# Reordering of the first token block's unit sequence, with matching shifts of the attention and statistics schedules and a different query sum-of-squares path

A Trainium2 kernel in Tile, reviewed for correctness before it was run.

## The reference

~~~python
import jax, jax.numpy as jnp
from jax import lax
import numpy as np
D_MODEL = 1024
BATCH = 1
SEQ = 2048
DEPTH = 1
CONV_WIDTH = D_MODEL
CONV_K = 3
N_Q_HEADS = 16
N_KV_HEADS = 4
HEAD_DIM = 64
ATTN_WIDTH = N_Q_HEADS * HEAD_DIM
KV_WIDTH = N_KV_HEADS * HEAD_DIM
WINDOW = 128
BLOCK = 128
N_BRANCHES = 2
EPS = 1e-6
NEG_INF = -1e30
IN_SIZES = (CONV_WIDTH, CONV_WIDTH, CONV_WIDTH, CONV_WIDTH,
            ATTN_WIDTH, KV_WIDTH, KV_WIDTH, ATTN_WIDTH,
            N_BRANCHES * D_MODEL)
IN_COLS = sum(IN_SIZES)
SPLIT_POINTS = tuple(int(c) for c in np.cumsum(IN_SIZES)[:-1])
kernel_name = "hybrid_shortconv_swa_sink_gated_block"
def rms_norm(x, g):
    xf = x.astype(jnp.float32)
    y = xf * lax.rsqrt(jnp.mean(xf * xf, axis=-1, keepdims=True) + EPS)
    return (y * g.astype(jnp.float32)).astype(x.dtype)
def causal_depthwise_conv(u, w):
    s = u.shape[1]
    up = jnp.pad(u, ((0, 0), (CONV_K - 1, 0), (0, 0)))
    y = up[:, 0:s] * w[0]
    for k in range(1, CONV_K):
        y = y + up[:, k:k + s] * w[k]
    return y
def sliding_window_attention(q, k, v, sinks):
    b, s = q.shape[0], q.shape[1]
    nb = s // BLOCK
    g = N_Q_HEADS // N_KV_HEADS
    qb = q.reshape(b, nb, BLOCK, N_KV_HEADS, g, HEAD_DIM)
    def band(t):
        tb = t.reshape(b, nb, BLOCK, N_KV_HEADS, HEAD_DIM)
        prev = jnp.pad(tb[:, :-1], ((0, 0), (1, 0), (0, 0), (0, 0), (0, 0)))
        return jnp.concatenate([prev, tb], axis=2)
    kb, vb = band(k), band(v)
    scale = HEAD_DIM ** -0.5
    scores = jnp.einsum('bnqhgd,bnkhd->bnhgqk', qb.astype(jnp.float32),
                        kb.astype(jnp.float32)) * scale
    blk = jnp.arange(nb)[:, None, None]
    q_pos = blk * BLOCK + jnp.arange(BLOCK)[None, :, None]
    k_pos = (blk - 1) * BLOCK + jnp.arange(2 * BLOCK)[None, None, :]
    diff = q_pos - k_pos
    valid = (diff >= 0) & (diff < WINDOW) & (k_pos >= 0)
    scores = jnp.where(valid[None, :, None, None], scores, NEG_INF)
    sink = sinks.astype(jnp.float32).reshape(N_KV_HEADS, g)[None, None, :, :, None, None]
    m = jnp.maximum(jnp.max(scores, axis=-1, keepdims=True), sink)
    p = jnp.exp(scores - m)
    p = p / (jnp.sum(p, axis=-1, keepdims=True) + jnp.exp(sink - m))
    out = jnp.einsum('bnhgqk,bnkhd->bnqhgd', p.astype(v.dtype), vb)
    return out.reshape(b, s, ATTN_WIDTH)
def hybrid_layer(x, norm_g, w_in, conv_w, q_norm_g, k_norm_g, sinks,
                 w_conv_out, w_attn_out, gate_b, w_out):
    b, s, _ = x.shape
    h = rms_norm(x, norm_g)
    u = jnp.einsum('bsd,dc->bsc', h, w_in)
    v_c, b_c, c_c, z_c, q, k, v, z_a, gate_logits = jnp.split(u, SPLIT_POINTS, axis=-1)
    y_c = b_c * causal_depthwise_conv(c_c * v_c, conv_w)
    y_c = y_c * jax.nn.silu(z_c)
    y_a = jnp.einsum('bsc,cd->bsd', y_c, w_conv_out)
    q = rms_norm(q.reshape(b, s, N_Q_HEADS, HEAD_DIM), q_norm_g)
    k = rms_norm(k.reshape(b, s, N_KV_HEADS, HEAD_DIM), k_norm_g)
    v = v.reshape(b, s, N_KV_HEADS, HEAD_DIM)
    o = sliding_window_attention(q, k, v, sinks) * jax.nn.silu(z_a)
    y_b = jnp.einsum('bsc,cd->bsd', o, w_attn_out)
    gates = jax.nn.sigmoid(gate_logits + gate_b)
    g_a, g_b = jnp.split(gates, N_BRANCHES, axis=-1)
    merged = g_a * y_a + g_b * y_b
    return x + jnp.einsum('bsd,de->bse', merged, w_out)
def setup_inputs(seed: int = 0) -> dict:
    key = jax.random.key(seed)
    ks = jax.random.split(key, 12)
    f32 = jnp.float32
    x = jax.random.normal(ks[0], (BATCH, SEQ, D_MODEL), f32)
    norm_g = 1.0 + 0.05 * jax.random.normal(ks[1], (DEPTH, D_MODEL), f32)
    w_in = jax.random.normal(ks[2], (DEPTH, D_MODEL, IN_COLS), f32) * D_MODEL ** -0.5
    conv_w = jax.random.normal(ks[3], (DEPTH, CONV_K, CONV_WIDTH), f32) * CONV_K ** -0.5
    q_norm_g = 1.0 + 0.05 * jax.random.normal(ks[4], (DEPTH, HEAD_DIM), f32)
    k_norm_g = 1.0 + 0.05 * jax.random.normal(ks[5], (DEPTH, HEAD_DIM), f32)
    sinks = 0.5 * jax.random.normal(ks[6], (DEPTH, N_Q_HEADS), f32)
    w_conv_out = jax.random.normal(ks[7], (DEPTH, CONV_WIDTH, D_MODEL), f32) * CONV_WIDTH ** -0.5
    w_attn_out = jax.random.normal(ks[8], (DEPTH, ATTN_WIDTH, D_MODEL), f32) * ATTN_WIDTH ** -0.5
    gate_b = 0.02 * jax.random.normal(ks[9], (DEPTH, N_BRANCHES * D_MODEL), f32)
    w_out = jax.random.normal(ks[10], (DEPTH, D_MODEL, D_MODEL), f32) * D_MODEL ** -0.5
    return {"x": x, "norm_g": norm_g, "w_in": w_in, "conv_w": conv_w,
            "q_norm_g": q_norm_g, "k_norm_g": k_norm_g, "sinks": sinks,
            "w_conv_out": w_conv_out, "w_attn_out": w_attn_out,
            "gate_b": gate_b, "w_out": w_out}
def reference(x, norm_g, w_in, conv_w, q_norm_g, k_norm_g, sinks,
              w_conv_out, w_attn_out, gate_b, w_out):
    for l in range(DEPTH):
        x = hybrid_layer(x, norm_g[l], w_in[l], conv_w[l], q_norm_g[l], k_norm_g[l],
                         sinks[l], w_conv_out[l], w_attn_out[l], gate_b[l], w_out[l])
    return x
_drawn_inputs = setup_inputs
def setup_inputs(seed=0):
    import zlib
    import numpy as np
    out = dict(_drawn_inputs(seed))
    spreads = {}
    factors = {'q_norm_g': 8.0, 'k_norm_g': 8.0, 'sinks': 200.0, 'gate_b': 8.0}
    for name, (base, spread) in spreads.items():
        noise = np.random.default_rng([zlib.crc32(name.encode()), seed]).standard_normal(out[name].shape)
        drawn = base * np.exp(spread * noise) if base else spread * noise
        out[name] = __import__('jax').numpy.asarray(drawn.astype(out[name].dtype))
    for name, factor in factors.items():
        out[name] = (out[name] * factor).astype(out[name].dtype)
    return out
~~~

## The kernel before

This version passed the check below.

Parts that the change does not touch are left out, as marked.

~~~python
from contextlib import ExitStack
import concourse.bass as bass
import concourse.tile as tile
from concourse import mybir
from concourse.masks import make_identity
from concourse._compat import with_exitstack
F32 = mybir.dt.float32
F32R = mybir.dt.float32r
I32 = mybir.dt.int32
AF = mybir.ActivationFunctionType
ALU = mybir.AluOpType
AX = mybir.AxisListType
P = 128
D = 1024
KC = D // P
T = 1024
H = 512
HB = H // P
NB = T // P
NH = 16
NKV = 4
G = NH // NKV
HD = 64
UC = 256
KP = KC // 2
EPS = 1e-6
NEG = -1e30
RSQRT_MAGIC = 0x5F3759DF
WARM = 10
Q_TWO = 0
WOVEN = 4
KV_BIG, W_FROM = 2, 8
W_LOADS = 0
KV_ORDER = 0
N_TAP, N_B = 3 * KC, 2 * KC
C_B, C_Q, C_K = N_TAP, N_TAP + N_B, N_TAP + N_B + 1
C_G = C_K + 1
C_S = C_G + KC
NC = C_S + NKV * 4
NC_WIDE = 96
COL_V, COL_B, COL_C, COL_Z = 0, 1024, 2048, 3072
COL_Q, COL_K, COL_VV, COL_ZA = 4096, 5120, 5376, 5632
COL_GA, COL_GB = 6656, 7680
COLS = {"q": COL_Q, "k": COL_K, "v": COL_VV, "b": COL_B, "ga": COL_GA, "gb": COL_GB, "z": COL_Z, "za": COL_ZA}
LH, UH = slice(0, HD), slice(HD, P)
QUADS = [slice(32 * k, 32 * k + 32) for k in range(4)]
TURN_WAIT = 3
V_, F_, B_, X_, L_, O_, S_ = 4, 2, 4, 9, 10, 13, 15
HALVES = (LH, UH)
FORMS = (1, 8, 5, 6, 2, 7, 3, 4)
Q_PARTS = [1, 4, 4, 0]
Q_SUMS = [8, 7, 6, 3]
ROOT = (1, 1, 1, 0)
BY_PE = [1, 1, 1, 0]
OP_X = [1, 1, 1, 6, 7, 7, 8, 11]
OP_P = [3, 2, 3, 4, 4, 4, 5, 6]
OP_L = [7, 8, 6, 6, 8, 7, 9, 7]
OP_R = [11, 13, 13, 14, 12, 14, 11, 14]
OP_F = [
    10, 15, 8, 12, 12, 18, 17, 19, 16, 16, 21, 22, 24, 22, 24, 24, 11, 15, 8, 11, 25, 23, 23, 25, 14,
    15, 19, 17, 29, 29, 29, 29]
OP_S = [15, 16, 16, 19, 21, 17, 23, 23, 20, 19, 22, 22, 27, 21, 23, 28]
OP_K = [11, 12, 18, 22, 8, 13, 20, 32, 15, 31, 26, 28, 39, 36]
SEQ0 = (
    "q0 q1 q2 q3 cv0 cv1 cv2 cv3 b0 cv4 cv5 b1 b2 cv6 cv7 b3 ga0 gb2 gb1 ga2 gb0 ga1 gb3 ga3 z0 "
    "z1 z2 z3 za0 za1 za2+za3 ya0+ya1 ya2+ya3 yb0+yb1 yb2+yb3")
SEQ1 = (
    "ga0+ga1 k q0 v q1 q2 cv0 q3 cv1 cv2 b0 cv3 ga3 b1 cv4 cv5 cv6 b2 cv7 gb1 b3 gb3 ga2 gb0 "
    "gb2 z0 z1 z2 z3 za0 za1 za2+za3 ya0+ya1 ya2+ya3 yb0+yb1 yb2+yb3")
STATS_AT = 115
ORDER = (1, 5, 6, 2, 7, 3, 4)
PAIR_PIECES = ((0, 0), (0, 1), (1, 0), (1, 1), (0, 2), (1, 2), (0, 3), (1, 3))
SUM_AT = {5: 0, 6: 1, 7: 2, 4: 3}
RAW_AT = {1: (0, 0), 2: (1, 0), 3: (1, 1)}
SET_AHEAD = 3
Z_AHEAD = 2
Y_AHEAD = 4
SET_STEP = 3
H_AT = (3, 15, 28, 80)
W_AT = [18, 30, 67, 84]
ADD_WAIT = 2
K_LOAD = 4
K_WAIT = 10
H_UP = 3
SUM_WAIT = 6
AT0 = [
    51, 56, 62, 66, 72, 78, 82, 87, 93, 99, 103, 108, 113, 119, 123, 127, 130, 135, 139, 142, 146, 149,
    153, 156, 160, 164, 167, 170, 174, 177, 181, 184]
AT1 = [
    41, 48, 56, 61, 67, 72, 75, 81, 84, 87, 90, 96, 99, 105, 109, 115, 119, 123, 126, 129, 132, 138,
    141, 144, 147, 150, 154, 157, 161, 164, 168, 174]
EVAC = {(0, 0): 3, (1, 1): 4, (0, 1): 5, (1, 0): 6}
@with_exitstack
def block_kernel(
    ctx: ExitStack,
    tc: tile.TileContext,
    x: bass.AP,
    xt: bass.AP,
    consts_in: bass.AP,
    wkv: bass.AP,
    w_in: bass.AP,
    w_conv_out: bass.AP,
    w_attn_out: bass.AP,
    w_out: bass.AP,
    out: bass.AP,
):
    nc = tc.nc
    S = x.shape[1]
    NT = S // T
    x2, out2, xt2, w_in2 = x[0], out[0], xt, w_in
    w_co, w_ao, w_o = w_conv_out, w_attn_out, w_out[0]
    consts = ctx.enter_context(tc.tile_pool(name="consts", bufs=1))
    oppool = ctx.enter_context(tc.tile_pool(name="oppool", bufs=28))
    wpool = ctx.enter_context(tc.tile_pool(name="wpool", bufs=8))
    rawpool = ctx.enter_context(tc.tile_pool(name="rawpool", bufs=4))
    big = ctx.enter_context(tc.tile_pool(name="big", bufs=19))
    upool = ctx.enter_context(tc.tile_pool(name="upool", bufs=2))
    small = ctx.enter_context(tc.tile_pool(name="small", bufs=12))
    ps_x = ctx.enter_context(tc.tile_pool(name="ps_x", bufs=2, space=bass.MemoryType.PSUM))
    ps_y = ctx.enter_context(tc.tile_pool(name="ps_y", bufs=1, space=bass.MemoryType.PSUM))
    ps_s = ctx.enter_context(tc.tile_pool(name="ps_s", bufs=1, space=bass.MemoryType.PSUM))
    ps_m = ctx.enter_context(tc.tile_pool(name="ps_m", bufs=3, space=bass.MemoryType.PSUM))
    dram = ctx.enter_context(tc.tile_pool(name="dram", bufs=1, space=bass.MemoryType.DRAM))
    def slot(shape, dt, name):
        return big.tile(shape, dt, tag="big", name=name)
    def optile(name, shape=(P, 2, H), dt=F32R):
        return oppool.tile(list(shape), dt, tag="op", name=name)
    def x_bank(name):
        return ps_x.tile([P, H], F32, tag="x", name=name)
    def mbank(name):
        return ps_m.tile([P, HB, P], F32, tag="m", name=name)
    ET = mybir.EngineType
    ctx.enter_context(tc.manual_schedule(
        engines={ET.PE, ET.Activation, ET.DVE, ET.Pool, ET.SP}))
    q2d = [[dram.tile([P, 2 * NB, 2, 2, HD], F32, name=f"q2d{t}_{j}") for j in range(NKV)]
           for t in range(NT)]
    kd = [dram.tile([NKV, P, 2, T], F32, name=f"kd{t}") for t in range(NT)]
    vd = dram.tile([NKV, HD, S // HD + 2, P], F32, name="vd")
    rkd = [None] + [dram.tile([NKV, 2 * NB, HD], F32, name=f"rkd{t}") for t in range(1, NT)]
    od = [dram.tile([KC, P, T], F32, name=f"od{t}") for t in range(NT)]
    ocd = [dram.tile([KC, P, T], F32, name=f"ocd{t}") for t in range(NT)]
    ycd = [dram.tile([KC, P, T], F32, name=f"ycd{t}") for t in range(NT)]
    hd = [None] + [dram.tile([KC, P, T], F32, name=f"hd{t}") for t in range(1, NT)]
    sd = {}
    for key in [(k, t) for t in range(NT) for k in "hca"][1:] + [("w", 0)]:
        sd[key] = dram.tile([4, KP, P, H], F32, name="sd" + "_".join(str(i) for i in key))
    yd = [dram.tile([KC, P, T], F32, name=f"yd{t}") for t in range(NT)]
    md = [dram.tile([KC, P, T], F32, name=f"md{t}") for t in range(NT)]
    gd = [[dram.tile([KC, P, T], F32, name=f"gd{t}_{i}") for i in range(2)] for t in range(NT)]
    def hs(q):
        return slice(q * H, (q + 1) * H)
    cols = consts.tile([P, NC_WIDE], F32, name="cols")[:, 0:NC]
# ... lines 153 to 156 left out
    seen = small.tile([P, 1], F32, tag="sx", bufs=3, name="seen")
    nc.scalar.activation(out=seen, in_=zf[:, 0:1], func=AF.Sqrt)
    ident = consts.tile([P, P], F32, name="ident")
# ... lines 160 to 167 left out
    mask_i = consts.tile([P, HD], I32, name="mask_i")
    for h in range(2):
        nc.gpsimd.tensor_copy(mask_i[HALVES[h]], mask_f[HALVES[h], h, :])
    negc = consts.tile([P, HD], F32, name="negc")
    nc.gpsimd.memset(negc, NEG)
    sink_r = cols[:, C_S:NC].rearrange("p (j h c) -> p j h c", h=2, c=2)
    nsink_r = consts.tile([P, NKV, 2, 2], F32, name="nsink_r")
    gqk = consts.tile([P, 1], F32, name="gqk")
    hbias = consts.tile([P, 2 * KC], F32, name="hbias")
# ... lines 177 to 179 left out
    def prep_cols():
# ... lines 181 to 183 left out
        nc.vector.tensor_scalar(
            out=hbias, in0=cols[:, C_B:C_Q], scalar1=0.5, scalar2=None, op0=ALU.mult)
        nc.vector.tensor_scalar(
            out=nsink_r, in0=sink_r, scalar1=-1.0, scalar2=None, op0=ALU.mult)
    def tap(i, c):
        return cols[:, i * KC + c : i * KC + c + 1]
    halo = consts.tile([P, KC, 2], F32, name="halo")
    class Woven:
        def __init__(self):
            self.steps, self.inside = [], False
        def one(self):
            if self.steps and not self.inside:
                self.inside = True
                self.steps.pop(0)()
# ... lines 198 to 218 left out
    def rsqrt(a, n, name, src, scale, then, root=False):
        r = small.tile([P, n], F32, tag="sm", name=f"{name}_r")
        t = small.tile([P, n], F32, tag="sm", name=f"{name}_t")
# ... lines 222 to 228 left out
        else:
            steps = [
                first,
                lambda: ts(out=t.bitcast(I32), in0=a.bitcast(I32), scalar1=1, scalar2=None,
                           op0=ALU.logical_shift_right),
                lambda: ts(out=r.bitcast(I32), in0=t.bitcast(I32), scalar1=-1, scalar2=RSQRT_MAGIC,
# ... lines 235 to 241 left out
    def split(hi, lo, src):
        nc.scalar.copy(hi, src)
        return vec.tensor_tensor(out=lo, in0=src, in1=hi.bitcast(F32), op=ALU.subtract)
    def add(o, a, b, eng=None):
        return (eng or vec).tensor_tensor(out=o, in0=a, in1=b, op=ALU.add)
    def sub(o, a, b, eng=None):
        return (eng or vec).tensor_tensor(out=o, in0=a, in1=b, op=ALU.subtract)
    def mul(o, a, b, eng=None):
        return (eng or vec).tensor_tensor(out=o, in0=a, in1=b, op=ALU.mult)
    plan, raws, ready, used, todo = [], {}, [], [0], []
    WRING, RAWS = 8, 4
    paired = set()
    live, rawlive = [0], [0]
    def load_half(i=None):
        if i is None:
            i = next(k for k in range(2 * len(plan)) if k not in raws)
        n, h = divmod(i, 2)
        kind, srcs, key = plan[n]
        name = "w" + "_".join(str(i) for i in key) + f"_raw{h}"
        if kind == "R":
            raw = rawpool.tile([P, 2, H], F32, tag="raw", name=name)
# ... lines 263 to 266 left out
        else:
            raw = rawpool.tile([P, 2, KP, P], F32, tag="raw", name=name)
# ... lines 269 to 277 left out
    def ahead_loads():
        n = todo[0][0] if todo else len(ready)
        while len(raws) < min(2 * len(plan), 2 * n + 4) and rawlive[0] < RAWS:
            load_half()
    def wpair(name):
        return [wpool.tile([P, KP * UC], F32R, tag="w", name=f"{name}{i}") for i in "hl"]
    def pieces_of(n):
# ... lines 285 to 293 left out
        if kind:
# ... lines 295 to 301 left out
            def single():
                if n in paired:
                    hl = [slot([P, KP, P], F32R, f"{name}_d{i}") for i in "hl"]
                else:
                    d = wpool.tile([P, 2, KP, P], F32R, tag="w", name=f"{name}_d")
# ... lines 307 to 309 left out
            def sums():
                ra, rb = raws[2 * n], raws[2 * n + 1]
                def f():
                    sub(ra[:, 0], ra[:, 0], rb[:, 0])
                    summed.append(vec.chain(
                        lambda: add(rb[:, 0], rb[:, 0], rb[:, 1]),
                        lambda: sub(rb[:, 1], rb[:, 1], ra[:, 0]),
                        lambda: sub(ra[:, 1], ra[:, 1], rb[:, 1])))
                return (lambda: None, f)
            summed = []
            def of_sums(*args):
# ... lines 321 to 346 left out
    def piece():
        if not todo and (len(ready) > used[0] or not open_prep()):
            return None
        n, i, cost, last, f = todo[0]
        need = [2 * n + i] if plan[n][0] == "P" else [2 * n, 2 * n + 1][: 1 + min(i, 1)]
        if live[0] + cost > WRING or any(k not in raws for k in need):
            return None
        todo.pop(0)
        live[0] += cost
        rawlive[0] -= last
        return f()
    def force(n, m):
        while m not in ready[n]:
            ab = piece()
            assert ab is not None, (plan[n], m, live)
            for f in ab:
                f()
# ... lines 364 to 370 left out
    Y0 = ps_y.tile([P, H], F32, tag="y", name="Y")
    USES = (({1, 2}, 2), ({5, 6}, 2), ({7, 3}, 2), ({4}, 1))
    done = {}
    B_AT = {(0, 0): 1, (1, 0): 2, (0, 1): 8, (1, 1): 3}
    def product(ps, u, n, ops, start):
        force(u, n)
        hi, lo = ready[u][n]
        for j in range(KP):
            b = ops[n][j]
            for i, (w, m) in enumerate(((hi, 0), (hi, 1), (lo, 0))):
                nc.tensor.matmul(
                    ps, lhsT=w[:, j, :], rhs=b[:, m, :],
                    start=start and j == 0 and i == 0, stop=j == KP - 1 and i == 2,
                    skip_group_check=not start)
        d = done.setdefault(u, set())
        d.add(n)
        live[0] -= sum(c for m, c in USES if n in m and m <= d and not (u in paired and n == 4))
    def spare(name):
        return consts.tile([P, H], F32, tag="s5", bufs=2, name=name)
    def flat_bank(name):
        return mbank(name).rearrange("p b q -> p (b q)")
    def sunit(key, ops, fin, two=False, other=False):
# ... lines 393 to 395 left out
        xb = bank(f"X{nm}")
        product(xb, u, 1, ops, True)
        Y = flat_bank(f"Y{nm}") if other else Y0
        nc.scalar.copy(Y, xb)
        yield
        if two:
            product(xb, u, 2, ops, False)
            fin(0, 0, xb)
            yield
        vb = bank(f"V{nm}")
        product(vb, u, 5, ops, True)
        s5 = spare(f"s5{nm}")
        nc.scalar.copy(s5, vb)
        yield
        product(Y, u, 6, ops, False)
        add(vb, s5, Y)
        yield
        if not two:
            product(xb, u, 2, ops, False)
            fin(0, 0, xb)
            yield
        product(Y, u, 7, ops, False)
        fin(1, 1, (Y, s5))
        yield
        product(vb, u, 3, ops, False)
        fin(0, 1, vb)
        yield
        product(Y, u, 4, ops, False)
        fin(1, 0, Y)
        yield
    def qunit(key, ops, fin):
        u = unit(key)
        nm = "_".join(str(i) for i in key)
        for q in range(2):
            for i in range(2):
                ps = x_bank(f"Q{nm}_{i}_{q}")
                for p in range(2):
                    force(u, (i, p))
                    hi, lo = ready[u][i, p]
                    for j in range(KP):
                        b = ops[B_AT[p, q]][j]
                        for k, (w, m) in enumerate(((hi, 0), (hi, 1), (lo, 0))):
                            nc.tensor.matmul(
                                ps, lhsT=w[:, j, :], rhs=b[:, m, :],
                                start=p == 0 and j == 0 and k == 0, stop=p == 1 and j == KP - 1 and k == 2)
                    if p:
                        fin(i, q, ps)
                        live[0] -= 2 * q
                    yield
    def kv_by_token(places, banks):
        for blocks, chunks, last in places:
            for c in chunks:
                hi, lo = ready[c // 4][c // 2 % 2]
                terms = ((0, hi), (1, hi), (0, lo))
                pairs = [(b, k) for b in blocks for k in range(3)]
                if c == 0 and blocks[0] == 0:
                    pairs.sort(key=lambda bk: bk[1])
                for b, k in pairs:
# ... lines 454 to 458 left out
                    nc.tensor.matmul(
                        banks[b], lhsT=x[:, m, i * P : (i + 1) * P], rhs=w[c % 2],
                        start=c == 0 and k == 0, stop=c == KC - 1 and k == 2)
                if last and c % 2 and c // 2 < KP - KV_BIG:
                    live[0] -= 2
            yield
    def into(dst, val, vector=False):
        if isinstance(val, tuple):
            add(dst, *val)
        elif vector:
            vec.tensor_copy(dst, val)
        else:
# ... lines 471 to 477 left out
    def x_load(t, b, eng):
# ... lines 479 to 481 left out
        return xt
    def x_square(xt, ss, i, junk=None):
        nc.scalar.activation(out=xt if junk is None else junk, in_=xt, func=AF.Square, accum_out=ss[:, i : i + 1])
    def x_rsqrt(t, b0, n, ss, dst, root=False):
        ms = small.tile([P, n], F32, tag="sm", name=f"ms{t}_{b0}")
        return rsqrt(ms, n, f"hr{t}_{b0}", ss, 1.0 / D, lambda r: nc.vector.tensor_copy(dst, r), root)
    def x_roots(t, q, rs, pt=None):
        if pt is None:
            pt = mbank(f"ptr{t}_{q}")
        for b in range(HB):
# ... lines 492 to 497 left out
    def x_norm(h, c, rb):
        vec.scalar_tensor_tensor(
            out=h, in0=h, scalar=gain(c), in1=rb, op0=ALU.mult, op1=ALU.mult)
    def new_op(nm, m, j, ops):
        o = optile(f"op{nm}_{m}_{j}")
        ops.setdefault(m, {})[j] = o
        return o
    def op_split(t, m, j, src, ops):
        o = new_op(f"h{t}", m, j, ops)
        split(o[:, 0], o[:, 1], src)
    def raw_load(t, q, c, st):
# ... lines 509 to 520 left out
    def second_sum(j, st):
        raw = st["raw"]
        sub(raw[2 * j, 0], raw[2 * j + 1, 1], raw[2 * j, 0])
    def last_sum(j, st, to=None):
        raw = st["raw"]
        o = st.setdefault("t4", {})[j] = raw[2 * j, 0] if to is None else to
        sub(o, raw[2 * j + 1, 0], raw[2 * j, 0])
    def form(t, m, j, st):
        raw = st["raw"]
        src = {8: (0, 1), 1: (0, 0), 2: (1, 0), 3: (1, 1), 5: (0, 0), 6: (0, 0), 7: (0, 1)}.get(m)
        op_split(t, m, j, raw[2 * j + src[0], src[1]] if src else st["t4"][j], st["ops"])
    tick = [0]
    at = {}
    def put(n, f):
        at.setdefault(max(n, tick[0] + 1), []).append(f)
    def later(f):
        put(tick[0] + 1, f)
    def run(gen):
        while True:
            tick[0] += 1
            if next(gen, gen) is gen:
                tick[0] -= 1
                return
            hi, lo = (piece() if tick[0] >= W_FROM else None) or (None, None)
            if hi:
                hi()
# ... lines 547 to 560 left out
    rtok = consts.tile([P, NB], F32, name="rtok")
    class KV:
        def __init__(self):
            self.banks, self.ss, self.nats = {}, {}, {}
        def squares(self, n):
            q, i = divmod(n, 2)
            if i == 0:
                self.ss[q] = small.tile([P, 4 * HB], F32, tag="ss", bufs=3, name=f"kss0_{q}")
# ... lines 569 to 593 left out
        def rms(self, q):
            ms = small.tile([P, 4 * HB], F32, tag="sm", name=f"k0_{q}_ms")
# ... lines 596 to 624 left out
    def head_rms(ss, name, then, root=False):
        ms = small.tile([P, 32], F32, tag="sm", name=f"{name}_ms")
        rsqrt(ms, 32, name, ss, 1.0 / HD, then, root)
    rqs = {}
    def squares_sum(a, name):
        got = small.tile([P, 32], F32, tag="sm", name=f"{name}_g")
        both = small.tile([P, 32], F32, tag="sm", name=f"{name}_b")
# ... lines 632 to 638 left out
    def fin_q(t, j):
        by_pe = t == 0 and BY_PE[j]
        ss = small.tile([P, 32 if by_pe else 64], F32, tag="ss" if by_pe else "ss4", bufs=3 if by_pe else 2, name=f"qss{t}_{j}")
        left = [4]
# ... lines 643 to 682 left out
        def rms():
            if by_pe:
                head_rms(ss, f"q{t}_{j}", by_query, t == 0 and ROOT[j])
            else:
                both, adds = squares_sum(ss, f"q{t}_{j}")
                vec.chain(*adds)
                head_rms(both, f"q{t}_{j}", by_query, t == 0 and ROOT[j])
        def by_query(r):
            rq = consts.tile([P, 2, HB, 2, 2], F32, tag="rq", bufs=4, name=f"rq{t}_{j}")
# ... lines 692 to 701 left out
    def fin_k(t):
        ss = small.tile([P, 64], F32, tag="ss4", bufs=2, name=f"kss{t}")
# ... lines 704 to 726 left out
        def kept(r):
            rt = small.tile([P, 32], F32, tag="sm", name=f"k{t}_rt")
# ... lines 729 to 766 left out
    lows = [consts.tile([P, 2, 2 * P], F32R, name=f"lows{i}") for i in range(2)]
    for kz in lows:
        nc.gpsimd.memset(kz.bitcast(F32), 0.0)
    def att_load(t, j, b):
        nm = f"{t}_{j}_{b}"
        gb = t * NB + b
        kz = lows[(j * NB + b) % 2]
        q2 = slot([P, 2, 2, P], F32R, f"q2_{nm}")
        nc.sync.dma_start(
            q2.bitcast(F32).rearrange("p h c x -> p (h c x)"),
            q2d[t][j][:, 2 * b : 2 * b + 2].rearrange("p h c e x -> p (h c e x)"))
        kq = slot([P, 2, 2 * P], F32R, f"kq_{nm}")
# ... lines 779 to 782 left out
        blocks = [(t, b - 1, 0, 2)] if b else [(t, 0, 1, 1)]
        if b == 0 and gb > 0:
            blocks.append((t - 1, NB - 1, 0, 1))
        for kt, k0, to, n in blocks:
            here, there = slice(to * P, (to + n) * P), slice(k0 * P, (k0 + n) * P)
            nc.sync.dma_start(kq[:, 0, here].bitcast(F32), kd[kt][j, :, 0, there])
            for c in range(2):
                nc.sync.dma_start(kz[HALVES[c], c, here].bitcast(F32), kd[kt][j, HALVES[c], 1, there])
        return q2, kq, kz
    def att_load_v(t, j, b):
        v2 = slot([P, 4, P], F32R, f"v2_{t}_{j}_{b}")
# ... lines 794 to 802 left out
    def att_scores(t, j, b, ld):
        first = t * NB + b == 0
        nm = f"{t}_{j}_{b}"
        q2, kq, kz = ld
        rv = rqs[t, j][:, b // HB, b % HB]
        sp = ps_s.tile([P, 2, 2, 2 * P], F32, tag="s", name=f"s{nm}")
        for h in range(2):
            skip = (2 - h) * HD if first else 0
            keys = slice(h * HD + skip, (h + 3) * HD)
            low = [(sp[:, h, :, skip : 3 * HD], kq[:, 1, h * P : (h + 1) * P], kz[:, :, keys])]
            high = [(sp[:, h, c, skip : 3 * HD], q2[:, h, c, :], kq[:, 0, keys]) for c in range(2)]
            for n, (to, w, x_) in enumerate(high + low if h else low + high):
                nc.tensor.matmul(
# ... lines 816 to 824 left out
        st = small.tile([P, 6, G], F32, tag="st", name=f"st{nm}")
# ... lines 826 to 847 left out
    def att_flip(t, j, b, p):
# ... lines 849 to 851 left out
        fd = dram.tile([P, G * P], F32, name=f"fd{nm}")
# ... lines 853 to 883 left out
    def att_values(t, j, b, pcv, v2):
        xh, xl, y = pcv
        po = mbank(f"po{t}_{j}_{b}").rearrange("p g q -> p (g q)")
        for h in range(2):
            cs = slice(h * 2 * P, (h + 1) * 2 * P)
            for n, (kind, xx) in enumerate(((2 + h, xh), (h, y), (2 + h, xl))):
                nc.tensor.matmul(
                    po[:, cs], lhsT=v2[:, kind, :], rhs=xx[:, :, h * HD : (h + 1) * HD],
                    start=h == 0 and n == 0, stop=n == 2, skip_group_check=h == 1)
        return po
    def att_out(t, j, b, po):
# ... lines 895 to 905 left out
    def fin_cv(t, k, ys):
        u = upool.tile([P, 2 * H + 2], F32, tag="u", name=f"u{t}_{k}")
        halves = [u[:, 2 : 2 + H], u[:, 2 + H :]]
        hold = {}
        def fin(i, q, val):
            if (i, q) == (0, 0):
                nc.scalar.copy(halves[0], val)
            elif (i, q) == (1, 1):
                hold["v"] = plain(val, f"vr{t}_{k}")
            elif (i, q) == (0, 1):
                mul(halves[1], val, hold["v"])
            else:
# ... lines 918 to 946 left out
    def fin_g(t, w, j):
# ... lines 948 to 959 left out
        return fin
    def sums_of(key, j, r, eng, n0=None):
        def first():
            sub(r[0, 0], r[0, 1], r[0, 0])
# ... lines 964 to 966 left out
        def second():
# ... lines 968 to 970 left out
            eng.dma_start(sd[key][3, j], r[1, 0])
        if n0 is not None:
            put(n0, first)
            put(n0 + 1, second)
# ... lines 975 to 980 left out
    def load_set(key, n0, ops):
        nm = "_".join(str(i) for i in key)
        raw = raw_of(key)
        for idx, m in enumerate(ORDER):
            for jj in range(2):
# ... lines 986 to 992 left out
                def ld(m=m, jj=jj, src=src, got=got):
                    if jj == 0:
                        pair = upool.tile([P, 2 * H + 2], F32, tag="u", name=f"in{nm}_{m}_{jj}")
# ... lines 996 to 1003 left out
                def put_in(i, m=m, jj=jj, got=got):
                    o = new_op(nm, m, 2 * jj + i, ops)
                    split(o[:, 0], o[:, 1], got[i])
                n = n0 + SET_STEP * idx + 2 + jj
# ... lines 1008 to 1084 left out
    def h_stats(t, n0):
        st = x_state(t)
        xs, rt, seen_ = st["x"], {}, {}
        def ld(b):
            xs[b] = upool.tile([P, 2 * H + 2], F32, tag="u", name=f"x{t}_{b}")[:, 0:D]
            r0 = t * T + b * P
            nc.gpsimd.dma_start(xs[b], x2[r0 : r0 + P, :])
        def square(b):
            if b % 2 == 0:
                st["ss"][b] = small.tile([P, 2], F32, tag="sx", bufs=3, name=f"ss{t}_{b}")
            x_square(xs[b], st["ss"][b - b % 2], b % 2)
        def norm(b0):
            q, i = divmod(b0, HB)
            if i == 0:
                rt[q] = small.tile([P, HB], F32, tag="sr", bufs=2, name=f"rt{t}_{q}")
            seen_[b0] = x_rsqrt(t, b0, 2, st["ss"][b0], rt[q][:, i : i + 2])
        for b in range(NB):
            put(n0 + 2 * b, lambda b=b: ld(b))
# ... lines 1103 to 1107 left out
    def h_prep(t, n0):
        st = x_state(t)
        rb = {}
        def roots(q):
            if q == 0:
                rb["banks"] = ps_s.tile([P, 2, HB, P], F32, tag="s", name=f"ptr{t}")
# ... lines 1114 to 1116 left out
        for j in range(KP):
            r = {}
            def ld(q, j=j, r=r):
                if j < H_UP and q == 0:
                    for p in range(2):
                        two = upool.tile([P, 2 * H + 2], F32, tag="u", name=f"h{t}_{2 * j + p}")
                        for k in range(2):
                            r[p, k] = two[:, hs(k)]
                for p in range(2):
                    if j >= H_UP:
                        r[p, q] = slot([P, H], F32, f"h{t}_{q}_{2 * j + p}")
                    c = 2 * j + p
                    nc.gpsimd.dma_start(
                        r[p, q], xt2[c * P : (c + 1) * P, t * T + q * H : t * T + (q + 1) * H])
            def norm(q, j=j, r=r):
                for p in range(2):
                    x_norm(r[p, q], 2 * j + p, rb[q])
                    if (p, q) != (0, 1):
                        nc.gpsimd.dma_start(hd[t][2 * j + p, :, hs(q)], r[p, q])
            n = n0 + 1 + H_AT[j]
            for q in range(2):
                put(n + q, lambda q=q, f=ld: f(q))
                put(n + q + 3, lambda q=q, f=norm: f(q))
            sums_of(("h", t), j, r, nc.gpsimd, n + 7)
    def both(a, b):
        for _ in a:
            yield
            next(b)
            yield
    NJ = KC // 2
    for t in range(NT):
        def s(key, *srcs):
            plan.append(("S", srcs, key))
        def at_(key, c0):
            s(key, (w_in2, c0), (w_in2, c0 + P))
        if t == 0:
            for i in range(2):
                plan.append(("R", wkv[i * H : (i + 1) * H], ("kv", i)))
        for word in (SEQ0, SEQ1)[t].split():
            both_ = word.split("+")
            for name in both_:
                if len(both_) > 1:
                    paired.add(len(plan))
                key, j = name.rstrip("0123456789"), int(name[-1]) if name[-1].isdigit() else None
                if key in ("ya", "yb"):
                    w = w_co if key == "ya" else w_ao
                    s((key, t, j), (w, j * UC), (w, j * UC + P))
                elif key == "cv":
                    s((key, t, j), (w_in2, COL_C + j * P), (w_in2, COL_V + j * P))
                elif j is None:
                    at_((key, t), COLS[key])
                else:
                    at_((key, t, j), COLS[key] + j * UC)
                if t == 0 and name == "q0":
                    plan[-1] = ("P",) + plan[-1][1:]
    for n in range(S // P // 2):
        t, c0 = divmod(2 * n * P, T)
        if n < 2:
            paired.add(len(plan))
        s(("o", n), (md[t], c0), (md[t], c0 + P))
    state = {}
    def x_state(t):
        return state.setdefault(t, {"raw": {}, "ops": {}, "x": {}, "ss": {}})
    st = x_state(0)
    raw, ops, xs = st["raw"], st["ops"], st["x"]
    xts, plain_ops = {}, {}
    FIRST_X = {(0, 0): (1,), (0, 1): (2, 3), (1, 0): (4,), (1, 1): (5,), (2, 0): (6,), (2, 1): (7,)}
    def xt_load(c, q):
        if c not in xts:
            xts[c] = optile(f"xt{c}", (P, T), F32)
        h = raw[c, q] = xts[c][:, hs(q)]
        nc.sync.dma_start(h, xt2[c * P : (c + 1) * P, hs(q)])
    xt_load(0, 0)
    for n in range(4):
        load_half(n)
    for _ in range(WARM):
        nc.tensor.matmul(Y0, lhsT=zero[:, :P], rhs=zero, start=True, stop=True)
    def plain_op(c, q):
        o = new_op("p", B_AT[c % 2, q], c // 2, plain_ops)
        h = raw[c, q]
        nc.scalar.activation(out=o[:, 0], in_=h, func=AF.Copy, scale=gain(c))
        vec.scalar_tensor_tensor(
            out=o[:, 1], in0=h, scalar=gain(c), in1=o[:, 0].bitcast(F32),
            op0=ALU.mult, op1=ALU.subtract)
    for n in range(2):
        open_prep()
    for n in range(KC // 2):
        u, h = divmod(n, 2)
        if n < KP - KV_BIG:
            live[0] += 2
            w = [[v[:, p * H : (p + 1) * H] for p in range(2)] for v in wpair(f"wkv{n}")]
        else:
            w = [[slot([P, H], F32R, f"wkv{n}_{p}{i}") for p in range(2)] for i in "hl"]
        ready[u][h] = w
        rawlive[0] -= 1
        for p in range(2):
            if n == p == 0:
                vec.tensor_copy(w[0][p], raws[n][:, p])
                plain_op(0, 0)
                sub(w[1][p], raws[n][:, p], w[0][p].bitcast(F32))
            else:
                plain_op(2 * n + p, 0)
                split(w[0][p], w[1][p], raws[n][:, p])
    used[0] = 2
    def first_w(n):
        if n == W_LOADS:
            for _ in range(2):
# ... lines 1224 to 1234 left out
    def stats(q, i0):
        if i0 == 0:
            st["ss"][q] = small.tile([P, HB], F32, tag="sx", bufs=3, name=f"ss0_{q}")
# ... lines 1238 to 1279 left out
    KV_AT = {"p": OP_K[:4], "v": OP_K[4:8], "r": OP_K[8:10], "b": OP_K[10:]}
# ... lines 1281 to 1287 left out
    def bank_of(b):
# ... lines 1289 to 1292 left out
        if b % 2 == 0:
            halves[b] = ps_s.tile([P, 2, H], F32, tag="s", name=f"kv{b}")
        return halves[b - b % 2][:, b % 2]
    first = [(range(HB), (c,), False) for c in range(KC)]
    run(kv_by_token(first, kv.banks))
    zero_prev()
    run(kv_by_token([((4 + 2 * n, 5 + 2 * n), (2 * k, 2 * k + 1), n == 1) for n, k in (
        ((0, 0), (0, 1), (0, 2), (0, 3), (1, 0), (1, 1), (1, 2), (1, 3)),
        ((0, 0), (0, 1), (1, 0), (1, 1), (0, 2), (0, 3), (1, 2), (1, 3)),
# ... lines 1302 to 1317 left out
            put(n + X_, step("x", lambda g, j=j, b=b: att_turn(t, j, b, g["b"])))
            put(n + L_, step("w", lambda g: att_low(g["x"])))
            put(n + O_, step("o", lambda g, j=j, b=b: att_values(t, j, b, g["w"], g["v"])))
            put(n + O_ + 1, step("z", lambda g, j=j, b=b: att_out(t, j, b, g["o"])))
            put(n + S_, step("t", lambda g, j=j, b=b: att_sum(t, j, b, g["z"])))
    def paired_units(units):
        (ka, oa, fa), (kb, ob, fb) = units
        run(both(sunit(ka, oa, fa), sunit(kb, ob, fb, other=True)))
    tick0 = 0
    for t in range(NT):
        ops = state[t]["ops"]
        ys, opa, opb = {}, {}, {}
        t0 = tick[0] + 1 if t else 1
        a0 = t0 + (14 if t else 0)
        attention(t, [a0 + n for n in (AT0, AT1)[t]])
        def unit_of(name, at_of):
            key, j = name.rstrip("0123456789"), int(name[-1]) if name[-1].isdigit() else None
            o = {"ya": opa, "yb": opb}.get(key, ops)
            if key == "k":
                return (key, t), o, fin_k(t)
            if key == "v":
                return (key, t), o, fin_v(t)
            if key == "q":
                fin = fin_q(t, j)
            elif key == "cv":
                fin = fin_cv(t, j, ys)
            elif key == "b":
                fin = fin_b(t, j, ys)
            elif key in ("ga", "gb"):
                fin = fin_g(t, int(key == "gb"), j)
            elif key == "z":
                fin = fin_z(t, j, lambda k, q: yd[t][k, :, hs(q)], "z", ("c", t), ycd[t], at_of, nc.sync)
            elif key == "za":
                fin = fin_z(t, j, lambda k, q: od[t][k, :, hs(q)], "za", ("a", t), ocd[t], at_of, nc.gpsimd)
            else:
                fin = fin_y(t, int(key == "yb"), j, at_of)
            return (key, t, j), o, fin
        if t + 1 < NT:
            h_stats(t + 1, tick[0] + STATS_AT)
        for word in (SEQ0, SEQ1)[t].split():
            n = tick[0] + 1
            if word == "z0":
                (h_prep if t + 1 < NT else w_prep)(*((t + 1,) if t + 1 < NT else ()), tick[0])
            if word == "za2+za3":
                load_set(("c", t), n, opa)
            if word == "ya2+ya3":
                load_set(("a", t), n, opb)
            if word == "yb2+yb3":
                load_set(("h", t + 1) if t + 1 < NT else ("w", 0), n, x_state(t + 1)["ops"])
            names = word.split("+")
            if len(names) > 1:
                paired_units([
                    unit_of(name, lambda e, i=i, n=n: n + 2 * e + i) for i, name in enumerate(names)])
            elif t == 0 and word == "q0":
                run(qunit(("q", 0, 0), ops, fin_q(0, 0)))
            else:
                run(sunit(*unit_of(word, lambda e, n=n: n + e)))
    fins = [fin_o(n) for n in range(S // P // 2)]
    for n, (fin, get) in enumerate(fins):
        if n == 1:
            continue
        pair_ = n == 0
        for k in range(1 + pair_):
            for i, iq in enumerate(((0, 0), (1, 1), (0, 1), (1, 0))):
                put(tick[0] + 1 + i * (1 + pair_), lambda iq=iq, get=fins[n + k][1]: get(*iq))
        if pair_:
            paired_units([(("o", k), state[NT]["ops"], fins[k][0]) for k in range(2)])
        else:
            run(sunit(("o", n), state[NT]["ops"], fin))
    assert not at, sorted(at)
def _layout(np, x, norm_g, w_in, conv_w, q_norm_g, k_norm_g, sinks, w_conv_out, w_attn_out, gate_b,
            w_out):
    def by_chunk(a):
        return a.reshape(-1, P).T
    def twice(a):
        return np.concatenate([a.reshape(HD, 1)] * 2)
    def branch(a):
        return a.reshape(KP, 2, P, -1, P).transpose(3, 2, 1, 0, 4).reshape(-1, P, KC * P)
    s = sinks.reshape(NKV, 1, 2, 2).transpose(3, 0, 1, 2)
    s = np.broadcast_to(s[:, None], (2, HD, NKV, 2, 2)).reshape(P, NKV * 4)
    cols = [by_chunk(conv_w), by_chunk(gate_b), twice(q_norm_g), twice(k_norm_g), by_chunk(norm_g), s]
    return {"x": x, "xt": x[0].T, "consts": np.concatenate(cols, axis=1),
            "wkv": w_in[0, :, COL_K:COL_ZA],
            "w_in": branch(w_in),
            "w_conv_out": branch(w_conv_out), "w_attn_out": branch(w_attn_out), "w_out": w_out}
def kernel(**inputs):
    import numpy as _np
    import concourse.bacc as _bacc
    from concourse.bass_utils import run_bass_kernel_spmd as _run
    nc = _bacc.Bacc(
        "TRN2", target_bir_lowering=False, num_devices=1, dynamic_dma_scratch_size=4096)
    arrays, args = {}, []
    for name, a in _layout(_np, **{k: _np.asarray(v) for k, v in inputs.items()}).items():
        a = _np.ascontiguousarray(a)
        arrays[f"in_{name}"] = a
        args.append(nc.dram_tensor(f"in_{name}", a.shape, mybir.dt.from_np(a.dtype), kind="ExternalInput").ap())
    args.append(nc.dram_tensor("out_0", arrays["in_x"].shape, F32, kind="ExternalOutput").ap())
    with tile.TileContext(nc) as tc:
        block_kernel(tc, *args)
    r = _run(nc, [arrays], core_ids=[0])
    return r.results[0]["out_0"]
~~~

## The change

The first projection unit of token block 0, the one computed with plain products while the operand forms are still being made, becomes gate unit `ga0` instead of `q0`. All four query units then run through the seven-product scheme. Their sums of squares leave the tensor engine (`BY_PE` all zero). Query units finish seven ticks later, so `AT0` and `STATS_AT` move by seven to keep the same distances.

~~~diff
--- before.py
+++ after.py
@@ -50,9 +50,9 @@
 FORMS = (1, 8, 5, 6, 2, 7, 3, 4)
 Q_PARTS = [1, 4, 4, 0]
 Q_SUMS = [8, 7, 6, 3]
 ROOT = (1, 1, 1, 0)
-BY_PE = [1, 1, 1, 0]
+BY_PE = [0, 0, 0, 0]
 OP_X = [1, 1, 1, 6, 7, 7, 8, 11]
 OP_P = [3, 2, 3, 4, 4, 4, 5, 6]
 OP_L = [7, 8, 6, 6, 8, 7, 9, 7]
 OP_R = [11, 13, 13, 14, 12, 14, 11, 14]
@@ -61,14 +61,14 @@
     15, 19, 17, 29, 29, 29, 29]
 OP_S = [15, 16, 16, 19, 21, 17, 23, 23, 20, 19, 22, 22, 27, 21, 23, 28]
 OP_K = [11, 12, 18, 22, 8, 13, 20, 32, 15, 31, 26, 28, 39, 36]
 SEQ0 = (
-    "q0 q1 q2 q3 cv0 cv1 cv2 cv3 b0 cv4 cv5 b1 b2 cv6 cv7 b3 ga0 gb2 gb1 ga2 gb0 ga1 gb3 ga3 z0 "
+    "ga0 q0 q1 q2 q3 cv0 cv1 cv2 cv3 b0 cv4 cv5 b1 b2 cv6 cv7 b3 gb2 gb1 ga2 gb0 ga1 gb3 ga3 z0 "
     "z1 z2 z3 za0 za1 za2+za3 ya0+ya1 ya2+ya3 yb0+yb1 yb2+yb3")
 SEQ1 = (
     "ga0+ga1 k q0 v q1 q2 cv0 q3 cv1 cv2 b0 cv3 ga3 b1 cv4 cv5 cv6 b2 cv7 gb1 b3 gb3 ga2 gb0 "
     "gb2 z0 z1 z2 z3 za0 za1 za2+za3 ya0+ya1 ya2+ya3 yb0+yb1 yb2+yb3")
-STATS_AT = 115
+STATS_AT = 122
 ORDER = (1, 5, 6, 2, 7, 3, 4)
 PAIR_PIECES = ((0, 0), (0, 1), (1, 0), (1, 1), (0, 2), (1, 2), (0, 3), (1, 3))
 SUM_AT = {5: 0, 6: 1, 7: 2, 4: 3}
 RAW_AT = {1: (0, 0), 2: (1, 0), 3: (1, 1)}
@@ -83,10 +83,10 @@
 K_WAIT = 10
 H_UP = 3
 SUM_WAIT = 6
 AT0 = [
-    51, 56, 62, 66, 72, 78, 82, 87, 93, 99, 103, 108, 113, 119, 123, 127, 130, 135, 139, 142, 146, 149,
-    153, 156, 160, 164, 167, 170, 174, 177, 181, 184]
+    58, 63, 69, 73, 79, 85, 89, 94, 100, 106, 110, 115, 120, 126, 130, 134, 137, 142, 146, 149,
+    153, 156, 160, 163, 167, 171, 174, 177, 181, 184, 188, 191]
 AT1 = [
     41, 48, 56, 61, 67, 72, 75, 81, 84, 87, 90, 96, 99, 105, 109, 115, 119, 123, 126, 129, 132, 138,
     141, 144, 147, 150, 154, 157, 161, 164, 168, 174]
 EVAC = {(0, 0): 3, (1, 1): 4, (0, 1): 5, (1, 0): 6}
@@ -1166,9 +1166,9 @@
                 elif j is None:
                     at_((key, t), COLS[key])
                 else:
                     at_((key, t, j), COLS[key] + j * UC)
-                if t == 0 and name == "q0":
+                if t == 0 and name == "ga0":
                     plan[-1] = ("P",) + plan[-1][1:]
     for n in range(S // P // 2):
         t, c0 = divmod(2 * n * P, T)
         if n < 2:
@@ -1367,10 +1367,10 @@
             names = word.split("+")
             if len(names) > 1:
                 paired_units([
                     unit_of(name, lambda e, i=i, n=n: n + 2 * e + i) for i, name in enumerate(names)])
-            elif t == 0 and word == "q0":
-                run(qunit(("q", 0, 0), ops, fin_q(0, 0)))
+            elif t == 0 and word == "ga0":
+                run(qunit(*unit_of(word, None)))
             else:
                 run(sunit(*unit_of(word, lambda e, n=n: n + e)))
     fins = [fin_o(n) for n in range(S // P // 2)]
     for n, (fin, get) in enumerate(fins):
~~~

## The check

The check is the build for the chip, then a run in the instruction-level simulator with its race detector on. The run must end, and the outputs must be finite and agree with the reference within bounds. The ways it can end:

A. it passes
B. a data race: two accesses to the same memory (SBUF, PSUM or DRAM) that nothing orders, a PSUM bank conflict among them
C. a semaphore race: a wait that different increments can meet, or an increment or clear that is not ordered with a wait and can change what the wait sees
D. deadlock or hang: instructions wait on each other for ever, whether the build finds the cycle, the simulator stops, or the run times out
E. NaN or inf turns up in an output or on the way
F. wrong values: finite, but they differ from the reference by more than the check allows
G. a read of memory that was never written or still holds another tile's data, or an access out of bounds
H. the build refuses the kernel: no space, an operand or instruction that the hardware rules do not allow, or a check of the builder such as low-precision accumulation
I. the chip stops the program with an error

## The review, before the run

**Tick arithmetic.** The `kv_by_token` runs take 8 + 8 ticks, one of the listed orders being picked. This matches `OP_F`: forms 1 and 2 are ready by 15, forms 8 and 3 by 19, form 4 by 29. `qunit` yields 8 times and `sunit` 7 times. Before and after the change, 24 units precede `z0`, so `z0` starts after tick 16 + 8 + 23·7 = 185. Query, `cv` and `b` units move by +7. From `gb2` onwards nothing moves, because `ga0` left that stretch.

**Plain unit.** `ga0` takes plan index 2 and kind "P", as `q0` did. Pieces, `live` counts and the forms in `B_AT` are unchanged. `unit_of(word, None)` is fine because `fin_g` takes no `at_of`. `t == 0` keeps block 1's `ga0+ga1` out. `fin_g` now gets a plain bank in all four calls, in another order, which should be harmless.

**`hbias`.** It is now read near tick 18 instead of about 132. `prep_cols` must precede that read, and its call is not visible. It also appears to make `gqk`, needed by the query units from about tick 29, so it is probably early. Small risk.

**Query sums.** The path without PE is already used by `q3` and by block 1. Combined with `ROOT` = 1 it is new. `vec.chain(*adds)` must be emitted before the root steps; the visible `steps = [...]` form suggests both are queued in order. `ss4` has two slots for four consecutive query units. `q2`'s sums first write it near tick 50, while `q0`'s sums start near 37. This is plausible. `sm` has 12 slots, enough for two chains of five tiles.

**Statistics.** The loads start at 16 + 122 = 138, after `b3` ends at 136. This is the same gap as before, so the two `upool` slots are safe.

**Attention output.** The last `att_sum` is at 192 + 15 = 207. `za0` starts at 214, so `od` is written before it is read.

**`ps_s`: least trust.** This pool has `bufs=1` and one tag "s". `att_scores` takes it whole: `sp = ps_s.tile([P, 2, 2, 2 * P], ...)`, two banks. `h_prep` takes the same slot: `rb["banks"] = ps_s.tile([P, 2, HB, P], F32, tag="s", name=f"ptr{t}")`. `h_prep(1, 185)` is called when `z0` comes up, so `roots` cannot run before tick 186.

The first normalisation is put at n0 + 1 + 3 + 3 = 192, so `roots(0)` must come by then. `x_norm` takes `rb[q]` as `in1`. The last ones come with `H_AT[3]` = 80, at 185 + 1 + 80 + 3 = 269 and 270. If `rb[q]` is a view of the bank, which the two-bank tile suggests, the slot is held until about tick 270.

Before the change the last attention block was at a0 + 184 = 185, the last tick before `h_prep`. That fits exactly. Now `AT0` ends in 184, 188, 191, giving ticks 185, 189 and 192. Attention is put at its own ticks, so if the scores run at n, the last two blocks ask for `sp` around or after the point where `ptr1` has the only slot.

If `rb[q]` is such a view, their score matmuls wait for `ptr1`'s release, which needs the `x_norm` instructions of tick 270 on VectorE. With `manual_schedule`, VectorE must first pass the softmax work that reads those scores. PE also sits in front of every later product. That is a cycle over a slot, found at build. Block 1 also runs attention past its `z0`, but it calls `w_prep` there, so it gives no proof of safety.

The escape is that hidden lines copy the broadcast roots of both halves to SBUF before those scores, or place `roots` only at tick 192 behind the last scores.

**Numerics.** The gate projection goes from seven-product to plain products and `q0` the other way. Both are existing precision paths.

Chances: A 24, B 2, C 1, D 60, E 1, F 3, G 5, H 4, I 0.

Forecast: D

## The result

The version deadlocked.

~~~text
DeadlockException: Deadlock detected!
Tile s0_3_6_6195 (needed by I-6196, InstMatmult from kernel.py::815) is waiting for a slot of tag 's' of pool 'ps_s' (bufs=1); all of that tag's slots are held by ptr1_6157.
If the tiles on a line above must be live at the same time, raise bufs= for their tag or give some of them another tag.
  line 1415, in kernel: with tile.TileContext(nc) as tc:
~~~

## The repair

A later version passed the same check. Against the failing version:

~~~diff
--- before.py
+++ after.py
@@ -78,20 +78,20 @@
 SET_STEP = 3
 H_AT = (3, 15, 28, 80)
 W_AT = [18, 30, 67, 84]
 ADD_WAIT = 2
 K_LOAD = 4
 K_WAIT = 10
 H_UP = 3
 SUM_WAIT = 6
 AT0 = [
-    58, 63, 69, 73, 79, 85, 89, 94, 100, 106, 110, 115, 120, 126, 130, 134, 137, 142, 146, 149,
-    153, 156, 160, 163, 167, 171, 174, 177, 181, 184, 188, 191]
+    58, 63, 69, 72, 78, 84, 88, 92, 98, 104, 108, 113, 117, 123, 127, 131, 133, 138, 142, 145,
+    148, 151, 155, 158, 162, 165, 168, 171, 175, 177, 181, 184]
 AT1 = [
     41, 48, 56, 61, 67, 72, 75, 81, 84, 87, 90, 96, 99, 105, 109, 115, 119, 123, 126, 129, 132, 138,
     141, 144, 147, 150, 154, 157, 161, 164, 168, 174]
 EVAC = {(0, 0): 3, (1, 1): 4, (0, 1): 5, (1, 0): 6}
 @with_exitstack
 def block_kernel(
     ctx: ExitStack,
     tc: tile.TileContext,
     x: bass.AP,
~~~

## Why

**The shared slot.** Pool `ps_s` has `bufs=1` and one tag, "s". Two of its users meet in block 0 near `z0`; a third, the `kv` banks, belongs to the token loops before the first unit. Attention takes the slot once per block with `sp = ps_s.tile([P, 2, 2, 2 * P], F32, tag="s", name=f"s{nm}")`. The preparation of block 1 takes it with `rb["banks"] = ps_s.tile([P, 2, HB, P], F32, tag="s", name=f"ptr{t}")`, whose name for t = 1 is `ptr1`.

**When `ptr1` arrives.** `h_prep` is called at `z0` with the current tick. The two KV runs take 16 ticks, the plain unit takes 8 and 23 further units take 7 each, so that tick is 16 + 8 + 161 = 185. `put` uses `max(n, tick[0] + 1)`, so nothing that `h_prep` puts runs before tick 186. Moving `ga0` to the front leaves this number as it was: 24 units, one of them plain, precede `z0` in both orders.

**When the attention blocks arrive.** For t = 0, `a0` is 1. The change adds seven to every entry of `AT0`. The last three go from 177, 181, 184 to 184, 188, 191, so their base ticks go from 178, 182, 185 to 185, 189, 192. Before the change every block had its base tick before 186. After it, the last two do not.

The tool names `s0_3_6`: t = 0, j = 3, b = 6. Counting blocks as `j * NB + b` gives entry 30, the first whose base tick (189) lies past `h_prep`. Entry 29 now has tick 185, the old last place, and the message raises no complaint about it.

**Order and cycle.** In code order the holder `ptr1` comes first and the waiter `s0_3_6` second; the numbers 6157 and 6195 agree. I-6196, a score matmul, needs the slot that `ptr1` holds. `ptr1` is freed only after its last reader.

The roots reach `x_norm` as `in1=rb` through `rb[q]`. The last of these calls are put at 185 + 1 + 80 + 3 = 269 and at 270, from `H_AT[3]` = 80. If `rb[q]` is a view of the bank, the slot is held until then.

The kernel runs under `tc.manual_schedule` for all engines, so each engine appears to keep the written order. I-6196 stops the tensor engine and every later `product` behind it. VectorE work of later units, such as `add(vb, s5, Y)`, needs those products. The `x_norm` calls of ticks 269 and 270 stand behind that work on VectorE. On that reading the release waits for the matmul, and the matmul waits for the release.

**The repair.** Only `AT0` changes. The entry that removes the reported fault is the last but one, where 188 becomes 181; the last goes from 191 to 184, and both are again the values of the version that passed. Base ticks are again 182 and 185, so all 32 blocks take the slot before `ptr1`. This is a cure: the two uses no longer overlap in the written order.

The first three entries, 58, 63 and 69, keep the shift of seven. Those between are compressed to make room, since entries 28 and 29 already stood at 181 and 184. Whether each of them had to move is not run. `SEQ0`, `BY_PE`, `STATS_AT`, the "P" test and the `qunit` call are untouched by the repair, so none of them had to be undone to clear the fault.

The tool's hint to raise `bufs` would not fit. The PSUM pools already take 2 + 1 + 2 + 3 = 8 banks, and the Trainium skill's page "PSUM — Partial Sum Buffer" gives eight per partition.

**Not settled.** The exact ticks of the roots' first write and of the scores within a block, which instruction is `ptr1`'s last reader, and which engine closes the cycle are inferred.

## On a chip

The build stops, so no program reaches a chip. Were these orders emitted as semaphore waits, and is the inferred cycle right, the tensor and vector engines would wait on each other for ever; this rests on the code's order and on the Trainium skill's page "Debugging Trainium Hangs", which lists unsatisfiable waits as a usual cause of kernel hangs, and it was not run.

## The review in hindsight

The review forecast D and named the right pool, holder and waiter. The deciding step was to put these two users of `ps_s` on one clock: `h_prep` at 185, attention "giving ticks 185, 189 and 192", against an old last block at 185, "the last tick before `h_prep`". It also closed off the tempting counterexample by noting that block 1 runs attention past its own `z0` but calls `w_prep` there.

The tool's tile, `s0_3_6`, is the block the review placed at 189, the first of the two it doubted. The escape it kept open, roots copied out before those scores or placed later, depended on the exact tick of `roots` and on what `rb[q]` is, so holding back some chance was fair.

## What to carry to other kernels

When a hand-made schedule is shifted as a whole, look for work at its end that is anchored to something that did not shift, and compare the two on one clock. For each tag with `bufs=1`, list every user, give each a first-write tick and a last-use tick, and see that no tile's first write now falls between another's first write and its last use. Spacing that is kept inside one table says nothing about its distance to a holder placed elsewhere. Before taking the advice to raise `bufs` in PSUM, count the banks of all pools.
